# A change to a kernel

A Trainium2 kernel in raw Bass. Each change is traced through the code before it is run; then its result is given, and at the end why.

## The inputs

From the reference program:

~~~python
D_MODEL = 1024
BATCH = 1
SEQ = 256
DEPTH = 1
HEAD_DIM = 64
SB_HEADS = 8
DIL_GROUPS = ((128, 1), (512, 4), (2048, 16))
DIL_HEADS_PER_GROUP = 4
N_DIL_GROUPS = len(DIL_GROUPS)
DIL_HEADS = DIL_HEADS_PER_GROUP * N_DIL_GROUPS
SB_WIDTH = SB_HEADS * HEAD_DIM
DIL_WIDTH = DIL_HEADS * HEAD_DIM
DIL_OUT_WIDTH = DIL_HEADS_PER_GROUP * HEAD_DIM
IN_COLS = 3 * SB_WIDTH + 3 * DIL_WIDTH + 2 * D_MODEL
Q_BLOCK = 128
ROPE_THETA = 10000.0
PEER_HEADS = 8
PEER_NKEYS = 128
PEER_EXPERTS = PEER_NKEYS * PEER_NKEYS
PEER_QDIM = 256
PEER_HALF = PEER_QDIM // 2
PEER_TOPK = 16
PEER_TOKEN_CHUNK = 128
N_MOD = 6
EPS = 1e-6
PLE_DIM = 256
SGU_CHUNK = 128
SGU_GROUPS = 8
SGU_WIDTH = D_MODEL
SGU_GROUP_DIM = SGU_WIDTH // SGU_GROUPS
ATT_HEADS = 16
ATT_WIDTH = ATT_HEADS * HEAD_DIM
MOBA_BLOCK = 256
MOBA_TOPK = 3
Q_CHUNK = 64
REL_BUCKETS = 32
REL_MAX_DIST = 1024
D_FF = 4 * D_MODEL
SPLITS = (SGU_WIDTH, SGU_WIDTH, ATT_WIDTH, ATT_WIDTH, ATT_WIDTH, D_MODEL, D_MODEL)
def setup_inputs(seed=0):
    out = dict(first_inputs(seed))
    for name, value in second_inputs(seed + 1).items():
        if name != "x":
            out[name + "_2"] = value
    return out
def setup_inputs(seed=0):
    import zlib
    import numpy as np
    out = dict(_drawn_inputs(seed))
    spreads = {}
    factors = {'b_ada': 5.446,
     'g_mix': 8.0,
     'g_ffn': 6.124,
     'ln_v_g_2': 4.943,
     'ln_v_b_2': 8.0,
     'norm_ple_g_2': 26.278}
    for name, (base, spread) in spreads.items():
        noise = np.random.default_rng([zlib.crc32(name.encode()), seed]).standard_normal(out[name].shape)
        drawn = base * np.exp(spread * noise) if base else spread * noise
        out[name] = __import__('jax').numpy.asarray(drawn.astype(out[name].dtype))
    for name, factor in factors.items():
        out[name] = (out[name] * factor).astype(out[name].dtype)
    return out
~~~

## The kernel

This version passes the check below. Parts that the changes do not touch are left out, as marked.

~~~python
from contextlib import ExitStack
import numpy as np
import concourse.bass as bass
from concourse import mybir
F32 = mybir.dt.float32
U32 = mybir.dt.uint32
ALU = mybir.AluOpType
ACT = mybir.ActivationFunctionType
AX = mybir.AxisListType
P = 128
T, D = 256, 1024
TT, KC = T // P, D // P
HD = 64
SBW, DILW = 512, 768
SB_PAIRS = SBW // P
# ... lines 16 to 19 left out
NU = TT * NH
DFF = 4096
AH = 16
NBUCK = 32
PLE = 256
EPS = 1e-6
SCALE = HD ** -0.5
GELU_A, GELU_C = 0.044715, float(np.sqrt(2.0 / np.pi))
NEG = -1e30
LOWEST = -3.0e38
# ... lines 30 to 40 stand in the diff
FIRST += [(s, c) for c in range(KC) for s in ("ga", "gb")]
FIRST += [("br0", c) for c in range(KC)]
FIRST += [("out0", c) for c in range(KC)]
FIRST += [("lsv", j) for j in range(SB_PAIRS)] + [("q0", half) for half in (0, 1)]
FIRST += [("ldv", j) for j in range(4)] + [("q1", half) for half in (0, 1)]
FIRST += [("lga", 0), ("lgb", 0)]
GROUPS = [("v0", 4), ("v1", 4), ("bq0", 4), ("bk0", 4), ("bq1", 4), ("bk1", 4), ("va0", 4), ("va1", 4), ("u0", 4), ("u1", 4),
          ("ga0", 4), ("ga1", 4), ("gb0", 4), ("gb1", 4), ("plp", 2), ("wo0", 4), ("wo1", 4)]
GROUPS += [(f"ff1{g}", 4) for g in range(8)] + [("ff20", 16), ("ff21", 16), ("ple0", 4), ("ple1", 4)]
WINDOW = {name: w for w, (name, _) in enumerate(GROUPS)}
# ... lines 51 to 66 left out
SHARED = len(FIRST)
for phase in range(-1, NH):
    u = phase + 3
    if phase in (3, 4):
        what = "br1" if phase == 3 else "out1"
        FIRST += [(what, c) for c in range(3)] + [(f"q{u}", 0), (what, 3), (f"q{u}", 1)] + [(what, c) for c in range(4, KC)]
    elif phase < 3:
        FIRST += late_gates(phase)[2 if phase < 0 else 0:2] + [(f"q{u}", 0), (f"q{u}", 1)] + late_gates(phase)[2:]
    else:
        FIRST += [(f"q{u}", 0), (f"q{u}", 1)]
TURNS = 0
for n in range(LEAD + QUARTERS):
    if n >= LEAD:
        FIRST.append(("w0", n - LEAD))
    if has_turn(n):
        if TURNS // TOPK + NH + 3 < NU and TURNS % TOPK in (5, 7):
            FIRST.append((f"q{TURNS // TOPK + NH + 3}", TURNS % TOPK // 7))
        TURNS += 1
assert TURNS == NH * TOPK
ALONE = len(FIRST)
FIRST += [("w1", n) for n in range(QUARTERS)]
KEPT = {("q8", half): ("q7", half) for half in (0, 1)}
SLOT, BEFORE = {}, {}
loads, held = [0] * RING, [None] * RING
order = list(range(RING))
for n, name in enumerate(FIRST):
    if n == SHARED:
        order = list(range(VR, RING))
    elif n == ALONE:
        order += list(range(VR))
# ... lines 97 to 109 left out
LAST = ((("ple0", 0, 512), ("ple1", 512, 1024)), (("ple0", 0, 512), ("ple1", 512, 768), ("ple1b", 768, 1024)))
# ... lines 111 to 113 left out
    def tick(self):
        self.n += 1
        return self.sem
# ... lines 117 to 123 left out
def build(nc, A, K, out):
    with ExitStack() as ctx:
        def sb(name, shape, dt=F32):
            return ctx.enter_context(nc.sbuf_tensor(name, shape, dt))
        def sem(name):
            return ctx.enter_context(nc.semaphore(name))
        ident = sb("ident", [P, P])
        ones = sb("ones", [P, P])
        eps_cols = sb("eps", [P, 2])
        eps, eps4 = eps_cols[:, 0:1], eps_cols[:, 1:2]
        xT = sb("xT", [P, KC, T])
        hT = sb("hT", [P, KC, T])
        tmp = sb("tmp", [P, KC, T])
        merged = sb("merged", [P, KC, T])
        roots = sb("roots", [P, 2, T])
        rt, rstd = roots[:, 0, :], roots[:, 1, :]
# ... lines 140 to 143 left out
        col = {n: vecT[:, KC * i:KC * (i + 1)] for i, n in enumerate(VECTORS)}
# ... lines 145 to 147 left out
        mod = [modT[:, KC * i:KC * (i + 1)] for i in range(6)]
        gain = sb("gain", [P, 2, KC])
# ... lines 150 to 168 left out
        qs, ks = carve(SB_PAIRS, T), carve(SB_PAIRS, T)
# ... lines 170 to 192 left out
        ada_sum = carve(3, 512)
# ... lines 194 to 252 left out
        ps = {b: None for b in BANKS}
        for b in ("M0", "M1", "SA"):
            ps[b] = ctx.enter_context(nc.psum_tensor(f"ps_{b}", [P, 512], F32))[:, :]
# ... lines 256 to 258 left out
        ps["T0"], ps["T1"] = twin[:, 0:512], twin[:, 512:1024]
        ps["OT"] = ctx.enter_context(nc.psum_tensor("ps_OT", [P, 512], F32))[:, :]
        done = {b: sem(f"done_{b}") for b in BANKS}
        free = {b: sem(f"free_{b}") for b in BANKS}
        claims = {b: 0 for b in BANKS}
        use = {}
# ... lines 265 to 268 left out
        ada_in = [sem(f"ada_in{s}") for s in range(4)]
        ada_used, ada_ready, mod_ready = sem("ada_used"), sem("ada_ready"), sem("mod_ready")
        setup_done, silu_half, silu_ready = sem("setup_done"), sem("silu_half"), sem("silu_ready")
        sq_ready = sem("sq_ready")
        scaled, h_norm1, h_norm2 = sem("scaled"), sem("h_norm1"), sem("h_norm2")
# ... lines 274 to 298 left out
        def last_tanh(lo, hi):
            return z2 if hi <= 512 else sq2[:, lo - 512:hi - 512]
# ... lines 301 to 307 left out
        def produced(name):
            bank, n = use[name]
            return done[bank], n + 1
        def emptied(name):
            bank, n = use[name]
            return free[bank], n + 1
        def released(name):
            return free[use[name][0]]
# ... lines 316 to 318 left out
        def tile_tok(t):
            return slice(t * P, (t + 1) * P)
        @block.tensor
        def _(pe):
            mm = nc.tensor.matmul
            projections = [0]
            def claim(bank, name):
                n = claims[bank]
                claims[bank] += 1
                use[name] = (bank, n)
                if n > 0:
                    pe.wait_ge(free[bank], n)
                return ps[bank]
            def claim_m(name):
                projections[0] += 1
                return claim(f"M{(projections[0] + 1) % 2}", name)
            def finish(m, name):
                m.then_inc(done[use[name][0]], 1)
            def tile(name):
# ... lines 338 to 351 stand in the diff
                    tile(t)
                lo, n = SLOT[tiles[0]][0], len(tiles)
                for c in range(KC):
                    m = mm(bank[:, 0:n * P], hT[:, c, tile_tok(tt)], ring[:, lo:lo + n, c, :],
# ... lines 356 to 371 stand in the diff
                return slice(HD * (hh % 2), HD * (hh % 2) + HD)
            def stick_scores0():
                for j in range(SB_PAIRS):
                    pe.wait_ge(*emptied(("sq", j)))
                    pe.wait_ge(*emptied(("sk", j)))
                banks = claim("SA", ("score0", 0)), claim("S0", ("score0", 1))
                for j in range(SB_PAIRS):
                    for g in range(2):
                        r = head_rows(g)
                        m = mm(banks[g][:, j * P:(j + 1) * P], ks[r, j, 0:P], qs[r, j, 0:P], start=True, stop=True)
                        if j == SB_PAIRS - 1:
                            finish(m, ("score0", g))
            def stick_sums0(g):
                bank = claim(f"T{g}", ("sums0", g))
                pe.wait_ge(stick_sp, g + 1)
                finish(mm(bank, tri, sp[:, g, :], start=True, stop=True), ("sums0", g))
            def stick_out0():
                bank = claim("OT", "stick0")
                pe.wait_ge(*emptied(("sv", 0)))
                for g in range(2):
                    r = head_rows(g)
                    pe.wait_ge(stick_p, g + 1)
                    for j in range(SB_PAIRS):
                        h = 2 * j + g
                        m = mm(bank[r, j * P:(j + 1) * P], vs[:, 0, h * HD:(h + 1) * HD], ez[:, g, j * P:(j + 1) * P],
                               start=True, stop=True)
                finish(m, "stick0")
            def stick_scores1(g):
                r = head_rows(g)
                for b, keys, name in (("S0", 0, "score1k0"), ("S1", 1, "score1k1")):
                    bank = claim(b, (name, g))
                    for j in range(SB_PAIRS):
                        m = mm(bank[:, j * P:(j + 1) * P], ks[r, j, tile_tok(keys)], qs[r, j, P:T], start=True, stop=True)
                    finish(m, (name, g))
            def stick_sums1(g):
                old, new = claim("SA", ("sums1k0", g)), claim("S1", ("sums1k1", g))
                pe.wait_ge(stick_sp, 2 + g + 1)
                mm(old, tri, sp[:, 0, :], start=True, stop=False)
                finish(mm(old, ones[:, :], sp[:, 1, :], start=False, stop=True), ("sums1k0", g))
                finish(mm(new, tri, sp[:, 1, :], start=True, stop=True), ("sums1k1", g))
            def stick_out1(g):
                bank = claim("OT", ("stick1", g))
# ... lines 414 to 416 left out
                for j in range(SB_PAIRS):
                    h = 2 * j + g
                    for keys in range(2):
                        m = mm(bank[r, j * P:(j + 1) * P], vs[:, keys, h * HD:(h + 1) * HD],
                               ez[:, keys, j * P:(j + 1) * P], start=keys == 0, stop=keys == 1)
                finish(m, ("stick1", g))
            def rotate(x):
                for s, kind in enumerate(("dq", "dk")):
                    bank = claim(f"T{s}", ("rot", x, s))
                    pe.wait_ge(*emptied((kind, x)))
                    finish(mm(bank[:, 0:T], rot, raw[:, x % 2, s, :], start=True, stop=True), ("rot", x, s))
            def pair(i, g):
                return DIL_G * i + g
            def dil_scores0(i, h):
                bank = claim(("SA", "S0")[h], ("dil0", i, h))
                pe.wait_ge(roped_ready, pair(i, DIL_G - 1) + 1)
                r = head_rows(h)
                for g in range(DIL_G):
                    x = pair(i, g)
                    m = mm(bank[:, g * P:(g + 1) * P], roped[r, x, 0, 0:P], roped[r, x, 1, 0:P], start=True, stop=True)
                finish(m, ("dil0", i, h))
            def dil_turn0(i, h):
                bank = claim(f"T{h}", ("turn0", i, h))
# ... lines 440 to 442 left out
                finish(m, ("turn0", i, h))
            def dil_out0(i):
                bank = claim("OT", ("dilo0", i))
# ... lines 446 to 503 left out
            def out1(t, k):
                bank = claim_m((f"out{t}", k))
                w = tile((f"out{t}", k))
                for c in range(KC):
                    if k == 0:
                        pe.wait_ge(merged_tile, KC * t + c + 1)
                    m = mm(bank[:, 0:P], w[:, c, :], tile_merged[:, c, :], start=c == 0, stop=c == KC - 1)
                finish(m, (f"out{t}", k))
            def tile_norm(bank, name, nth):
                b = claim(bank, name)
                for c in range(KC):
                    pe.wait_ge(sq_ready, KC * nth + c + 1)
                    m = mm(b[:, 0:P], ones[:, :], squares[:, c, :], start=c == 0, stop=c == KC - 1)
                finish(m, name)
            def norm_part(c):
                pe.wait_ge(sq_ready, KC + c + 1)
                m = mm(ps["SA"][:, 0:P], ones[:, :], squares[:, c, :], start=c == 0, stop=c == KC - 1)
                if c == KC - 1:
                    finish(m, ("norm2", 0))
            def turn_rows(t, half, b):
                bank = claim(b, ("rows", t, half))
                for n in range(4):
                    c = 4 * half + n
                    pe.wait_ge(h_norm2, KC * t + c + 1)
                    m = nc.tensor.transpose(bank[:, n * P:(n + 1) * P], hT[:, c, tile_tok(t)], ident[:, :])
                finish(m, ("rows", t, half))
            def query(u, half):
                t, h = divmod(u, NH)
                name = (f"q{u}", half)
                bank = claim_m(name) if u < NH + 3 else claim("SA", name)
                w = tile(name)
                for c in range(KC):
                    if u in (0, NH) and half == 0:
                        pe.wait_ge(h_norm2, KC * t + c + 1)
                    m = mm(bank[:, 0:P], w[:, c, :], hT[:, c, tile_tok(t)], start=c == 0, stop=c == KC - 1)
                finish(m, (f"q{u}", half))
            def scores(u):
                bank = claim("OT", ("sub", u))
                for half in range(2):
                    pe.wait_ge(*emptied((f"q{u}", half)))
                    m = mm(bank[:, half * NK:(half + 1) * NK], qT[:, 2 * (u % 2) + half, :],
                           keysT[:, 2 * head_of(u) + half, :], start=True, stop=True)
                finish(m, ("sub", u))
            def half_scores(half):
                name = ("sub", 0, half)
                bank = claim(("OT", "T0")[half], name)
                pe.wait_ge(*emptied(("q0", half)))
                finish(mm(bank[:, 0:NK], qT[:, half, :], keysT[:, half, :], start=True, stop=True), name)
            def accumulate(u, k):
# ... lines 553 to 558 left out
                if first:
                    claim("T0", ("y", t, 0))
                    claim("T1", ("y", t, 1))
                pe.wait_ge(diag_ready, i + 1)
                pe.wait_ge(v_in[n % VR], 16 * (n // VR + 1))
                low = mm(twin[:, 0:512], dg[:, i % 8, :], v_ring[n % VR][:, 0:512], start=first, stop=last)
                high = mm(twin[:, 512:1024], dg[:, i % 8, :], v_ring[n % VR][:, 512:1024], start=first, stop=last)
                if last:
                    finish(low, ("y", t, 0))
                    finish(high, ("y", t, 1))
# ... lines 569 to 572 left out
            def turn_x(t, half):
                bank = claim(("S0", "S1")[half], ("xrows", t, half))
                for n in range(4):
                    c = 4 * half + n
                    pe.wait_ge(x_out1, KC * t + c + 1)
                    m = nc.tensor.transpose(bank[:, n * P:(n + 1) * P], xT[:, c, tile_tok(t)], ident[:, :])
                finish(m, ("xrows", t, half))
            def spread_gt2(half):
                bank = claim(("S0", "S1")[half], ("gt2", half))
                pe.wait_ge(diag2_ready, 1)
                m = mm(bank, ones[:, :], gt2_diag[:, 4 * half:4 * half + 4, :], start=True, stop=True)
                finish(m, ("gt2", half))
            pe.wait_ge(setup_done, 3)
            pe.wait_ge(vec_in, 16)
            pe.wait_ge(silu_ready, 1)
            bank = claim("SA", "norm1")
            for c in range(KC):
# ... lines 590 to 605 stand in the diff
            stick_sums0(0)
            stick_sums0(1)
            both_tiles(("dq", 0))
            both_tiles(("dk", 0))
            stick_out0()
            ada_columns(5)
            pe.wait_ge(const2_in, 5 * 16)
            both_tiles(("dq", 1))
            both_tiles(("dk", 1))
            rotate(0)
            both_tiles(("dq", 2))
            both_tiles(("dk", 2))
            rotate(1)
            both_tiles(("dq", 3))
            both_tiles(("dk", 3))
            rotate(2)
            ada_columns(6)
            both_tiles(("dq", 4))
            both_tiles(("dk", 4))
# ... lines 625 to 628 left out
            both_tiles(("dq", 5))
            both_tiles(("dk", 5))
            rotate(4)
            ada_columns(7)
# ... lines 633 to 640 left out
            ada_columns(8)
            for c in range(KC):
# ... lines 643 to 647 left out
                elif c == 2:
                    ada_columns(9)
# ... lines 650 to 655 left out
            for k in range(KC):
                out1(0, k)
                if k == 1:
                    claim("SA", ("norm2", 0))
# ... lines 660 to 662 left out
            ada_columns(10)
            ada_columns(11)
# ... lines 665 to 668 left out
            for half in range(2):
                turn_rows(0, half, f"T{half}")
# ... lines 671 to 674 left out
            values(("lsv", 1), 1, [("lsv", j) for j in range(SB_PAIRS)])
# ... lines 676 to 894 left out
        def last_use(name):
            what, n = name
            if what == "q7":
                return ("q8", n)
            if what == "sv":
                return ("sv", 0)
            if what == "lsv":
                return ("lsv", 1)
            if what == "dv":
                return ("dvA", 0) if n < 4 else ("dvB", 1)
            if what == "ldv":
# ... lines 906 to 908 left out
        def _(eng):
            eng.dma_start(vecT[:, :], K["vecT"]).then_inc(vec_in, 16)
            eng.dma_start(xT[:, :, :].rearrange("p c t -> p (c t)"), A["x"]).then_inc(x_in, 16)
            for dst, n in ((tri, "tri"), (stick_neg, "stick_neg")):
                eng.dma_start(dst, K[n]).then_inc(const_in, 16)
            def source(name):
                what, n = name
                if what in ("sq", "sk", "sv", "lsv"):
                    return w_in_v[:, ("q", "k", "v").index(what[-1]) * SB_PAIRS + n, :]
                if what in ("dq", "dk"):
                    i, g = divmod(n, DIL_G)
                    return w_in_v[:, 12 + 6 * ("dq", "dk").index(what) + 2 * g + i, :]
                if what in ("dv", "ldv"):
                    return w_in_v[:, 24 + n, :]
                if what[-2:] in ("ga", "gb"):
                    return w_in_v[:, 30 + KC * ("ga", "gb").index(what[-2:]) + n, :]
                if what in ("br0", "br1"):
                    return w_br_v[:, n, :]
                if what in ("out0", "out1"):
                    return w_out_v[:, n, :]
                if what in ("w0", "w1"):
                    return w_second_v[:, n, :]
                return w_pq_v[:, 2 * head_of(int(what[1:])) + n, :]
            def first_tiles(lo, hi):
                for name in FIRST[lo:hi]:
                    if name in KEPT:
                        continue
                    slot, _ = SLOT[name]
                    free_slot(name, slot)
                    src = source(name)
                    n = src.shape[1]
                    eng.dma_start(ring[:, slot].rearrange("p c n -> p (c n)")[:, 0:n], src).then_inc(tile_in[slot], 16)
            def free_slot(name, slot):
                held = BEFORE[name]
                if name[0] == "w1" and slot < VR and held[0] != "w1":
                    eng.wait_ge(v_used, rows["PE"])
                    eng.wait_ge(v_added, rows["DVE"])
                elif held is None:
                    return
                elif held[0] in ("w0", "w1") and isinstance(quarter_done[held], int):
                    eng.wait_ge(w_used, quarter_done[held])
                elif held[0] in ("w0", "w1"):
# ... lines 951 to 958 stand in the diff
            eng.dma_start(keysT[:, :, :].rearrange("p a b -> p (a b)"), A["peer_keys"]).then_inc(key_in, 16)
            first_tiles(12, FIRST.index(("q9", 0)))
            eng.wait_ge(*produced(("out1", KC - 1)))
            eng.wait_ge(h_norm2, TT * KC)
            eng.dma_start(sgu_mask, K["sgu_mask"]).then_inc(mask_in, 16)
            eng.dma_start(sguT.rearrange("p a b -> p (a b)"), A["w_sgu_spatial_2"]).then_inc(mask_in, 16)
            eng.dma_start(pT[:, :, :].rearrange("p a b -> p (a b)"), A["p_2"]).then_inc(tables_in, 16)
            eng.dma_start(rel0.rearrange("p a b -> p (a b)"), A["rel0"]).then_inc(tables_in, 16)
            eng.dma_start(bsT, A["b_sgu_spatial_2"]).then_inc(tables_in, 16)
            eng.dma_start(vec_a, A["g_final"].partition_broadcast(P)).then_inc(vec_a_in, 16)
            eng.dma_start(vec_b, A["ln_v_g_2"].partition_broadcast(P)).then_inc(vec_b_in, 16)
            first_tiles(FIRST.index(("q9", 0)), ALONE - 12)
            for n in range(VR):
                first_tiles(ALONE + 4 + n, ALONE + 5 + n)
                first_tiles(ALONE - 12 + n, ALONE - 11 + n)
            first_tiles(ALONE - 4, ALONE + 4)
            eng.wait_ge(u_used, NU * TOPK)
            eng.dma_start(rel1.rearrange("p a b -> p (a b)"), A["rel1"]).then_inc(rel1_in, 16)
            first_tiles(ALONE + RING, len(FIRST))
            eng.wait_ge(o_ready, 2)
# ... lines 979 to 985 stand in the diff
            nc.gpsimd.memset(eps4, 4 * EPS).then_inc(setup_done, 1)
            pool.wait_ge(ada_in[3], 16)
            for ch in range(4, 12):
                if ch < 6:
                    pool.wait_ge(*produced(("ada", ch - 4)))
                else:
                    pool.wait_ge(ada_used, ch - 5)
                pool.dma_start(ada_slots[ch % 2], w_ada_v[ch]).then_inc(ada_in[ch % 2], 16)
            def gather_u(u, k):
# ... lines 995 to 1000 left out
            def gather_v(u, k):
# ... lines 1002 to 1004 left out
                else:
                    for name in reversed(FIRST[:SHARED]):
# ... lines 1007 to 1023 left out
        def _(act):
            st = Steps(act_step)
            F = nc.scalar.activation
            def copy(name, dst, width=T):
                act.wait_ge(*produced(name))
                F(dst, ps[use[name][0]][:, 0:width], ACT.Copy).then_inc(released(name), 1)
            def own():
                act.wait_ge(st.sem, st.now())
            def stick_soft0(g):
# ... lines 1033 to 1037 left out
                F(ez[:, g, :], ez[:, g, :], ACT.Ln, bias=ones[:, 0:1]).then_inc(stick_ln, 1)
# ... lines 1039 to 1041 left out
            def stick_take(name, r, t):
                act.wait_ge(*produced(name))
                F(osb[r, :, tile_tok(t)], ps["OT"][r, :].rearrange("p (j t) -> p j t", t=P), ACT.Copy)\
                    .then_inc(free["OT"], 1)
            def stick_old(g):
                act.wait_ge(*produced(("score1k0", g)))
                F(zm[:, 0, :], ps["S0"], ACT.Copy, scale=SCALE).then_inc(free["S0"], 1)
            def stick_soft1(g):
# ... lines 1050 to 1055 left out
                F(ez, ez, ACT.Ln, bias=ones[:, 0:1]).then_inc(stick_ln, 1)
# ... lines 1057 to 1064 left out
            def dil_scale(t, i, h):
                n = (384, 768)[t]
                act.wait_ge(dil_inv, 4 * t + 2 * i + h + 1)
                F(sd[:, h, 0:n], sd[:, h, 0:n], ACT.Copy, scale=dil_rcp[:, h:h + 1]).then_inc(dil_p, 1)
            def dil_take(t, i):
                act.wait_ge(*produced((f"dilo{t}", i)))
                F(odl[:, i, tile_tok(t)], ps["OT"][:, 0:P], ACT.Copy).then_inc(free["OT"], 1)
            def turned0(i, h):
                copy(("turn0", i, h), pt[:, h, 0:384], 384)
            def turned1(i, h):
                for part in range(2):
                    copy(("turn1", i, h, part), pt[:, h, 384 * part:384 * (part + 1)], 384)
            def tile_squares(t, c):
                F(squares[:, c, :], xT[:, c, tile_tok(t)], ACT.Square).then_inc(sq_ready, 1)
            def tile_root(name, t):
                act.wait_ge(*produced(name))
                F(rt[:, tile_tok(t)], ps[use[name][0]][:, 0:P], ACT.Sqrt, bias=eps, scale=1.0 / D)\
                    .then_inc(released(name), 1)
# ... lines 1083 to 1089 stand in the diff
                copy((f"q{u}", half), qT[:, 2 * (u % 2) + half, :], P)
            def score_take(u):
                act.wait_ge(*produced(("sub", u)))
                F(sub[:, u % 3].rearrange("p a n -> p (a n)"), ps["OT"][:, 0:2 * NK], ACT.Copy).then_inc(free["OT"], 1)
            def gate_expo(u):
                s = u % 2
                act.wait_ge(best_ready, u + 1)
                F(gate_w[:, s, :], best[:, s, :], ACT.Exp, bias=gate_n[:, s, :], accum_out=gate_s[:, s, :])\
                    .then_inc(gate_exp, 1)
            def gelu_tanh(u):
                act.wait_ge(act_arg, u + 1)
                F(act_t[:, u % 2, :], act_b[:, u % 2, :], ACT.Tanh, scale=GELU_C).then_inc(act_tanh, 1)
            def diagonal(u, k):
# ... lines 1103 to 1109 left out
                F(dg[:, i % 8, :], ident[:, :], ACT.Copy, scale=wgt[:, u % 2, k:k + 1]).then_inc(diag_ready, 1)
            def gate_tile(t, s, c, name):
                act.wait_ge(*produced(name))
                F(gate[:, t * KC + c, s, :], ps[use[name][0]][:, 0:P], ACT.Tanh, scale=0.5).then_inc(released(name), 1)
            act.wait_ge(vec_in, 16)
            F(silu_c[:, 0, :], col["c"], ACT.Tanh, scale=0.5).then_inc(silu_half, 1)
            act.wait_ge(setup_done, 3)
            F(warm[:, 0:1], eps, ACT.Sqrt)
            act.wait_ge(x_in, 16)
            for c in range(KC):
# ... lines 1120 to 1141 stand in the diff
            for g in range(2):
                stick_prob0(g)
            dil_raw(0)
            stick_take("stick0", slice(0, P), 0)
            for x in range(1, 5):
                dil_raw(x)
            for h in range(2):
                dil_expo(0, 0, h)
            dil_raw(5)
            for h in range(2):
                dil_scale(0, 0, h)
            copy(("dvA", 0), vd[:, 0, 0:512], 512)
            turned0(0, 0)
            copy(("dvB", 0), vd[:, 0, 512:768])
            turned0(0, 1)
            copy(("dvB", 1), vd[:, 1, 512:768])
            dil_take(0, 0)
            for c in range(KC):
                for s, name in enumerate((("ga", c), ("gb", c))):
# ... lines 1161 to 1177 left out
            for half in range(2):
                query_take(0, half)
                copy(("sub", 0, half), sub[:, 0, half, :], NK)
            for half in range(2):
                copy(("rows", 0, half), h_rows[0][:, half * 512:(half + 1) * 512], 512)
# ... lines 1183 to 1186 left out
            def beside(phase, k):
                at = (phase, k)
                if at == (-1, 1):
                    stick_soft1(0)
                    copy(("lsv", 1), vs[:, 1, :], SBW)
                    copy(("ldvA", 1), vd[:, 1, 0:512], 512)
                elif at == (-1, 6):
                    stick_prob1(0)
                elif at == (-1, 9):
                    stick_take(("stick1", 0), slice(0, HD), 1)
# ... lines 1197 to 1201 left out
                elif at == (0, 5):
                    stick_take(("stick1", 1), slice(HD, P), 1)
# ... lines 1204 to 1272 left out
            def gelu_take(name, t, n):
# ... lines 1274 to 1278 left out
                F(z2, ps[use[(name, t)][0]], ACT.Copy, scale=col2[:, R4:R4 + 1]).then_inc(released((name, t)), 1)
# ... lines 1280 to 1284 left out
            def scaled_copy(name, t, dst):
                act.wait_ge(*produced((name, t)))
                F(dst, ps[use[(name, t)][0]], ACT.Copy, scale=col2[:, R4:R4 + 1]).then_inc(released((name, t)), 1)
            def turned(name, dst):
                act.wait_ge(*produced(name))
                F(dst, ps[use[name][0]].rearrange("p (c t) -> p c t", t=P), ACT.Copy).then_inc(released(name), 1)
# ... lines 1291 to 1304 left out
            def gate_tanh(name, t, n):
# ... lines 1306 to 1310 left out
                F((z2, sq2)[n % 2], ps[use[(name, t)][0]], ACT.Tanh, scale=col2[:, R4H:R4H + 1])\
                    .then_inc(released((name, t)), 1)
# ... lines 1313 to 1316 left out
            def taken(t, w, q):
# ... lines 1318 to 1382 left out
                elif 18 <= w <= 25 and q == 0:
# ... lines 1384 to 1386 left out
                    F((z2, sq2)[g % 2], ps[use[name][0]], ACT.Relu).then_inc(released(name), 1)
                elif 18 <= w <= 25 and q == 3:
# ... lines 1389 to 1391 left out
                    F(ffT[:, 4 * g:4 * g + 4, :], ps[use[name][0]].rearrange("p (c t) -> p c t", t=P), ACT.Square)\
                        .then_inc(released(name), 1)
# ... lines 1394 to 1421 left out
            def ple_tanh(t, part):
                name, lo, hi = LAST[t][part]
                act.wait_ge(r6_ready, t + 1)
                act.wait_ge(*produced((name, t)))
                F(last_tanh(lo, hi), ps[use[(name, t)][0]][:, 0:hi - lo], ACT.Tanh, scale=col2[:, R6H:R6H + 1])\
                    .then_inc(released((name, t)), 1)
                act.wait_ge(*emptied((name, t)))
                act.sem_inc(ple_th, 1)
            def last_squares(t, part):
                _, lo, hi = LAST[t][part]
                act.wait_ge(x_ple, 2 * t + part + 1)
                square_sum(t, x_tok[:, t, lo:hi], v_att[:, 1, lo:hi], X7_SQ + part).then_inc(last_sq, 1)
            def second_block(t, step):
# ... lines 1435 to 1442 left out
                for w, (name, count) in enumerate(GROUPS):
# ... lines 1444 to 1457 left out
                F(half_of(o_tok, 0), half_of(o_tok, 0), ACT.Copy, scale=col2[:, R7:R7 + 1]).then_inc(st.tick(), 1)
# ... lines 1459 to 1479 left out
            def no_step():
                pass
            second_block(0, gather_step)
            second_block(1, no_step)
        @block.vector
        def _(dve):
            st = Steps(dve_step)
            V = nc.vector
            def own():
# ... lines 1489 to 1499 stand in the diff
                        m = V.tensor_scalar(a, w, silu_c[:, 1, 0:1], None, ALU.mult)
                    else:
                        own()
                        m = V.scalar_tensor_tensor(a, w, silu_c[:, 1, c:c + 1], a, ALU.mult, ALU.add)
                    if c < KC - 1:
                        m.then_inc(st.tick(), 1)
                m.then_inc(ada_ready, 1)
                if ch >= 4:
                    dve.wait_ge(ada_ready, ch + 1)
                    dve.sem_inc(ada_used, 1)
            def ada_bias(ch):
                bank = ps[use[("ada", ch)][0]]
                dve.wait_ge(*produced(("ada", ch)))
                V.tensor_tensor(modT[:, 4 * ch:4 * ch + 4], bank[:, 0:4], b_ada_col[:, 4 * ch:4 * ch + 4], ALU.add)\
                    .then_inc(released(("ada", ch)), 1)
                dve.wait_ge(*emptied(("ada", ch)))
                dve.sem_inc(mod_ready, 1)
            def masked(n):
                return stick_neg.unsqueeze(1).broadcast_to([P, n, P])
            def heads(ap):
                return ap.rearrange("p (h t) -> p h t", t=P)
            def stick_mask0(g):
                dve.wait_ge(*produced(("score0", g)))
                V.scalar_tensor_tensor(heads(zm[:, g, :]), heads(ps[use[("score0", g)][0]]), SCALE, masked(4), ALU.mult, ALU.add)\
                    .then_inc(released(("score0", g)), 1)
# ... lines 1525 to 1529 left out
            def stick_less0(g):
                dve.wait_ge(*produced(("sums0", g)))
                V.tensor_tensor(zm[:, g, :], zm[:, g, :], ps[f"T{g}"], ALU.subtract).then_inc(released(("sums0", g)), 1)
                dve.wait_ge(*emptied(("sums0", g)))
                dve.sem_inc(stick_d, 1)
            def stick_mask1(g):
# ... lines 1536 to 1538 left out
                V.scalar_tensor_tensor(heads(zm[:, 1, :]), heads(ps["S1"]), SCALE, masked(4), ALU.mult, ALU.add)\
                    .then_inc(released(("score1k1", g)), 1)
# ... lines 1541 to 1545 left out
            def stick_less1(g):
                dve.wait_ge(*produced(("sums1k0", g)))
                V.tensor_tensor(zm[:, 0, :], zm[:, 0, :], ps["SA"], ALU.subtract).then_inc(released(("sums1k0", g)), 1)
                dve.wait_ge(*produced(("sums1k1", g)))
                V.tensor_tensor(zm[:, 1, :], zm[:, 1, :], ps["S1"], ALU.subtract).then_inc(released(("sums1k1", g)), 1)
# ... lines 1551 to 1553 left out
            def turn_pair(x):
                if x > 0:
                    dve.wait_ge(roped_ready, x)
                for s in range(2):
                    dve.wait_ge(*produced(("rot", x, s)))
                    V.tensor_tensor(rope_b[:, s, :], ps[f"T{s}"][:, 0:T], sinT, ALU.mult).then_inc(free[f"T{s}"], 1)
                V.tensor_tensor(rope_a, raw[:, x % 2], cosT.unsqueeze(1).broadcast_to([P, 2, T]), ALU.mult)\
# ... lines 1561 to 1565 left out
            def dil_mask0(i, h):
                bank = ps[use[("dil0", i, h)][0]]
                dve.wait_ge(*produced(("dil0", i, h)))
                V.scalar_tensor_tensor(sd[:, h, 0:384], bank[:, 0:384], SCALE, dil_neg[:, 0:384], ALU.mult, ALU.add)\
                    .then_inc(released(("dil0", i, h)), 1)
                dve.wait_ge(*emptied(("dil0", i, h)))
                V.tensor_reduce(dil_neg_max[:, h:h + 1], sd[:, h, 0:384], AX.X, ALU.max, negate=True).then_inc(dil_max, 1)
            def dil_mask1(i, h):
                for part, (name, lo, hi) in enumerate((("dil1a", 0, 512), ("dil1b", 512, 768))):
                    dve.wait_ge(*produced((name, i, h)))
                    V.scalar_tensor_tensor(sd[:, h, lo:hi], ps[f"S{part}"][:, 0:hi - lo], SCALE,
                                           dil_neg[:, 384 + lo:384 + hi], ALU.mult, ALU.add)\
                        .then_inc(released((name, i, h)), 1)
# ... lines 1579 to 1584 left out
            def merge(t, c):
# ... lines 1586 to 1591 left out
                V.scalar_tensor_tensor(b, gate[:, t * KC + c].rearrange("p a n -> p (a n)"), 1.0, bank[:, 0:2 * P],
                                       ALU.add, ALU.mult).then_inc(released((f"br{t}", c)), 1)
                dve.wait_ge(*emptied((f"br{t}", c)))
                V.tensor_tensor(tile_merged[:, c, :], b[:, 0:P], b[:, P:2 * P], ALU.add).then_inc(merged_tile, 1)
            def out1_update(t, k):
# ... lines 1597 to 1599 left out
                V.scalar_tensor_tensor(xs, bank[:, 0:P], half_gt1[:, k:k + 1], xs, ALU.mult, ALU.add)\
                    .then_inc(released((f"out{t}", k)), 1)
                dve.wait_ge(*emptied((f"out{t}", k)))
                dve.sem_inc(x_out1, 1)
            def tile_inverse(name, t):
                dve.wait_ge(*emptied(name))
                V.reciprocal(rstd[:, tile_tok(t)], rt[:, tile_tok(t)]).then_inc(st.tick(), 1)
                own()
            def tile_scale(t):
                tile_inverse(("norm2", t), t)
                for half in range(2):
                    cs = slice(4 * half, 4 * half + 4)
                    V.tensor_tensor(squares[:, cs, :], xT[:, cs, tile_tok(t)],
                                    rstd[:, tile_tok(t)].unsqueeze(1).broadcast_to([P, 4, P]), ALU.mult).then_inc(scaled, 1)
# ... lines 1614 to 1629 left out
            def route_best(u):
                own()
                V.tensor_copy(i16f, i16).then_inc(st.tick(), 1)
                V.tensor_tensor(cand, s16[:, 0, :].unsqueeze(2).broadcast_to([P, TOPK, TOPK]),
                                s16[:, 1, :].unsqueeze(1).broadcast_to([P, TOPK, TOPK]), ALU.add).then_inc(st.tick(), 1)
                top16(best[:, u % 2, :], pos, cand.rearrange("p a b -> p (a b)"), cand_w)
            def route_index(u):
# ... lines 1637 to 1643 left out
                V.tensor_tensor(hot, pos_f.rearrange("p a k -> p (a k)").unsqueeze(2).broadcast_to([P, 2 * TOPK, TOPK]),
                                iota.unsqueeze(1).broadcast_to([P, 2 * TOPK, TOPK]), ALU.is_equal).then_inc(st.tick(), 1)
                own()
                for half in range(2):
                    part = hot[:, half * TOPK:(half + 1) * TOPK, :]
                    V.tensor_tensor(part, part, i16f[:, half, :].unsqueeze(1).broadcast_to([P, TOPK, TOPK]), ALU.mult)\
# ... lines 1650 to 1684 left out
                    .then_inc(st.tick(), 1)
                dve.wait_ge(act_tanh, u + 1)
                V.scalar_tensor_tensor(act_a[:, s, :], act_t[:, s, :], 1.0, x, ALU.add, ALU.mult).then_inc(st.tick(), 1)
                own()
                V.tensor_tensor(wgt[:, s, :], act_a[:, s, :], gate_w[:, s, :], ALU.mult).then_inc(wgt_ready, 1)
            dve.wait_ge(silu_half, 1)
            V.tensor_scalar(silu_c[:, 0, :], silu_c[:, 0, :], 0.5, 0.5, ALU.mult, ALU.add).then_inc(st.tick(), 1)
            own()
            V.tensor_tensor(silu_c[:, 1, :], silu_c[:, 0, :], col["c"], ALU.mult).then_inc(silu_ready, 1)
            dve.wait_ge(silu_ready, 1)
# ... lines 1695 to 1711 stand in the diff
            for g in range(2):
                stick_mask0(g)
            for g in range(2):
                stick_soft0(g)
            for g in range(2):
                stick_less0(g)
            ada_chunk(5)
            ada_bias(5)
            dve.wait_ge(const2_in, 5 * 16)
            turn_pair(0)
            ada_chunk(6)
            turn_pair(1)
            turn_pair(2)
            ada_bias(6)
            ada_chunk(7)
# ... lines 1727 to 1733 left out
            ada_bias(7)
            ada_chunk(8)
            turn_pair(5)
            ada_bias(8)
            ada_chunk(9)
# ... lines 1739 to 1742 left out
            ada_bias(9)
            ada_chunk(10)
            ada_chunk(11)
            V.scalar_tensor_tensor(gain[:, 1, :], mod[4], 1.0, col["g_ffn"], ALU.add, ALU.mult).then_inc(st.tick(), 1)
            V.tensor_scalar(half_gt1[:, :], mod[2], 0.5, None, ALU.mult).then_inc(st.tick(), 1)
# ... lines 1748 to 1753 left out
            ada_bias(10)
            ada_bias(11)
# ... lines 1756 to 1841 left out
            def residual(t):
# ... lines 1843 to 1847 left out
                for half in range(2):
                    name = ("y", t, half)
                    dve.wait_ge(*produced(name))
                    V.tensor_tensor(half_of(product, half), ps[use[name][0]], half_of(gt2_row, half), ALU.mult)\
                        .then_inc(released(name), 1)
# ... lines 1853 to 1862 left out
            def turned(name, dst, gains):
                dve.wait_ge(*produced(name))
                V.tensor_tensor(dst, ps[use[name][0]].rearrange("p (c t) -> p c t", t=P),
                                gains.unsqueeze(2).broadcast_to([P, 4, P]), ALU.mult).then_inc(released(name), 1)
            def half_turned(name, t, half, dst, gains):
                cs = slice(4 * half, 4 * half + 4)
# ... lines 1869 to 1902 left out
            def second_soft(t, a):
# ... lines 1904 to 1907 left out
                for g in range(2):
                    name = ("s", t, a, g)
                    dve.wait_ge(*produced(name))
                    V.scalar_tensor_tensor(s[:, 2 * g * W:2 * (g + 1) * W].rearrange("p (j k) -> p j k", k=W),
                                           ps[use[name][0]][:, 0:2 * W].rearrange("p (j k) -> p j k", k=W), SCALE,
                                           table[:, 4 * a + g:4 * a + g + 3:2, :], ALU.mult, ALU.add)\
                        .then_inc(released(name), 1)
# ... lines 1915 to 1921 left out
            def second_take(t, a):
# ... lines 1923 to 1925 left out
                V.tensor_tensor(y_b[:, a * 256:(a + 1) * 256].rearrange("p (h d) -> p h d", d=HD),
                                ps["SA"][:, 0:256].rearrange("p (h d) -> p h d", d=HD),
                                soft_inv[:, 4 * a:4 * a + 4].unsqueeze(2).broadcast_to([P, 4, HD]), ALU.mult)\
                    .then_inc(released(name), 1)
            def mix_take(t, half):
# ... lines 1931 to 1937 left out
                m.then_inc(released(name), 1)
# ... lines 1939 to 1951 left out
            def out2_add(t, half):
# ... lines 1953 to 1955 left out
                V.scalar_tensor_tensor(xs, ps[use[name][0]], 0.25, xs, ALU.mult, ALU.add).then_inc(released(name), 1)
# ... lines 1957 to 1965 left out
            def ff2_add(t, half):
# ... lines 1967 to 1970 left out
                V.scalar_tensor_tensor(xs, ps[use[name][0]], c2(R5), xs, ALU.mult, ALU.add).then_inc(released(name), 1)
                dve.wait_ge(*emptied(name))
                dve.sem_inc(x_ff2, 1)
            def ple_add(t, part):
                _, lo, hi = LAST[t][part]
                th, xs = last_tanh(lo, hi), x_tok[:, t, lo:hi]
                dve.wait_ge(ple_th, 2 * t + part + 1)
                dve.wait_ge(*emptied((f"plp{lo // 512}", t)))
                V.scalar_tensor_tensor(th, th, 1.0, ple[:, lo:hi], ALU.add, ALU.mult).then_inc(st.tick(), 1)
# ... lines 1980 to 2053 left out
            def second_block(t, step):
# ... lines 2055 to 2073 left out
                for part in range(1, len(LAST[t])):
                    ple_add(t, part)
                    if part == len(LAST[t]) - 1:
                        _, lo, hi = LAST[t][part]
# ... lines 2078 to 2111 left out
    half = HD // 2
# ... lines 2113 to 2123 left out
    before = np.where(p[:, None] < p[None, :], 0, NEG)
# ... lines 2125 to 2194 left out
~~~

## The check

Each version is built for the chip and then run in the instruction-level simulator with its race detector on. The run must end, and the outputs must be finite and agree with the reference within bounds. A version can fail by a data race, a semaphore race, a deadlock, NaN or inf, wrong values, a read of memory that it has not written, or a refusal by the build. The simulator fills memory that was never written with NaN and refuses most reads of bytes that still belong to an earlier tile.

## Change 1, to the kernel above

~~~diff
--- before.py
+++ after.py
@@ -30,11 +30,14 @@
 RING = 12
 EARLY = 6
 UR, VR = 6, 8
-BY_TENSOR = (2, 2, 1, 1) + 8 * (0,)
+BY_TENSOR = (2, 1, 2, 2) + 8 * (0,)
+CHUNKS = (0, 2, 1, 3) + tuple(range(4, 12))
+NTH = {ch: n for n, ch in enumerate(CHUNKS)}
 ARENA = 28964
 BANKS = ("M0", "M1", "SA", "S0", "S1", "T0", "T1", "OT")
 VECTORS = ("c", "g_mix", "g_ffn", "g_final", "norm_mix_g_2", "norm_ffn_g_2", "norm_ple_g_2", "norm_final_g_2")
-FIRST = [(s, j) for lo in (0, 2) for j in (lo, lo + 1) for s in ("sq", "sk")]
+STICKS = [(s, j) for lo in (0, 2) for s in ("sq", "sk") for j in (lo, lo + 1)]
+FIRST = list(STICKS)
 FIRST += [("sv", j) for j in range(SB_PAIRS)]
 FIRST += [(s, x) for x in range(6) for s in ("dq", "dk")]
 FIRST += [("dv", j) for j in range(6)]
@@ -338,14 +341,24 @@
                 slot, landed = SLOT[name]
                 pe.wait_ge(tile_in[slot], landed)
                 return ring[:, slot]
-            def both_tiles(name, fresh=False):
+            def both_tiles(name):
                 bank = claim_m(name)
                 w = tile(name)
                 for c in range(KC):
-                    if fresh:
-                        pe.wait_ge(h_norm1, c + 1)
                     m = mm(bank[:, 0:T], w[:, c, :], hT[:, c, :], start=c == 0, stop=c == KC - 1)
                 finish(m, name)
+            def stick_half(i, half):
+                name, b, lo = STICKS[i], ("M0", "M1", "T0", "T1")[i // 2], i % 2 * T
+                if half == i % 2 == 0:
+                    claims[b] += 1
+                use[name] = (b, claims[b] - 1)
+                w = tile(name)
+                for c in range(4 * half, 4 * half + 4):
+                    if i == 0:
+                        pe.wait_ge(h_norm1, c + 1)
+                    m = mm(ps[b][:, lo:lo + T], w[:, c, :], hT[:, c, :], start=i % 2 == c == 0, stop=i % 2 == 1 and c == KC - 1)
+                if half == i % 2 == 1:
+                    finish(m, name)
             def values(name, tt, tiles):
                 bank = claim_m(name)
                 for t in tiles:
@@ -356,16 +369,16 @@
                            start=c == 0, stop=c == KC - 1)
                 finish(m, name)
             def ada_columns(ch):
-                bank = claim("S0" if ch in (0, 2, 10) else "S1", ("ada", ch))
+                bank = claim("S0" if ch in (0, 1, 10) else "S1", ("ada", ch))
                 if ch < 4:
                     pe.wait_ge(ada_in[ch], 16)
                     for b in range(BY_TENSOR[ch]):
                         for c in range(KC):
                             mm(bank[:, b:b + 1], ada_slots[ch][:, c, b * P:(b + 1) * P], silu_c[:, 1, c:c + 1],
                                start=c == 0, stop=c == KC - 1)
-                pe.wait_ge(ada_ready, ch + 1)
+                pe.wait_ge(ada_ready, NTH[ch] + 1)
                 for b in range(BY_TENSOR[ch], 4):
-                    m = mm(bank[:, b:b + 1], ada_sum[:, ch % 3, b * P:(b + 1) * P], ones[:, 0:1],
+                    m = mm(bank[:, b:b + 1], ada_sum[:, NTH[ch] % 3, b * P:(b + 1) * P], ones[:, 0:1],
                            start=True, stop=True)
                 finish(m, ("ada", ch))
             def head_rows(hh):
@@ -590,16 +603,17 @@
                 pe.wait_ge(sq_ready, c + 1)
                 m = mm(bank[:, 0:T], ones[:, :], tmp[:, c, :], start=c == 0, stop=c == KC - 1)
             finish(m, "norm1")
-            for ch in range(4):
-                ada_columns(ch)
-            both_tiles(("sq", 0), fresh=True)
-            for name in (("sk", 0), ("sq", 1), ("sk", 1)):
-                both_tiles(name)
-            both_tiles(("sq", 2))
-            both_tiles(("sk", 2))
-            ada_columns(4)
-            both_tiles(("sq", 3))
-            both_tiles(("sk", 3))
+            ada_columns(0)
+            ada_columns(2)
+            for i in range(len(STICKS)):
+                stick_half(i, 0)
+                if i == 4:
+                    ada_columns(1)
+            ada_columns(3)
+            for i in range(len(STICKS)):
+                stick_half(i, 1)
+                if i == 5:
+                    ada_columns(4)
             pe.wait_ge(const_in, 2 * 16)
             stick_scores0()
             values(("sv", 0), 0, [("sv", j) for j in range(SB_PAIRS)])
@@ -951,8 +965,12 @@
                     eng.wait_ge(*produced(quarter_done[held]))
                 else:
                     eng.wait_ge(*produced(last_use(held)))
+            eng.wait_ge(ada_in[2], 16)
+            first_tiles(0, 3)
+            eng.wait_ge(ada_in[1], 16)
+            first_tiles(3, 6)
             eng.wait_ge(ada_in[3], 16)
-            first_tiles(0, 12)
+            first_tiles(6, 12)
             for dst, n in ((rot, "rot"), (cosT, "cos"), (sinT, "sin"), (dil_neg, "dil_neg"), (iota, "iota")):
                 eng.dma_start(dst, K[n]).then_inc(const2_in, 16)
             eng.dma_start(ident[:, :], K["ident"]).then_inc(ident_in, 16)
@@ -979,7 +997,7 @@
             eng.dma_start(out[0, tile_tok(1), 512:1024], o_tok[:, 512:1024]).then_inc(out_done, 16)
         @block.gpsimd
         def _(pool):
-            for ch in range(4):
+            for ch in CHUNKS[:4]:
                 pool.dma_start(ada_slots[ch], w_ada_v[ch]).then_inc(ada_in[ch], 16)
             nc.gpsimd.memset(ones[:, :], 1.0).then_inc(setup_done, 1)
             nc.gpsimd.memset(eps, EPS).then_inc(setup_done, 1)
@@ -1083,7 +1101,7 @@
             def tile_shift(t):
                 for c in range(KC):
                     if c % 4 == 0:
-                        act.wait_ge(scaled, 2 * t + 1 + c // 4 + 1)
+                        act.wait_ge(scaled, 2 + 2 * t + c // 4 + 1)
                     F(hT[:, c, tile_tok(t)], squares[:, c, :], ACT.Identity, bias=mod[3][:, c:c + 1],
                       scale=gain[:, 1, c:c + 1]).then_inc(h_norm2, 1)
             def query_take(u, half):
@@ -1120,22 +1138,20 @@
                 F(tmp[:, c, :], xT[:, c, :], ACT.Square).then_inc(sq_ready, 1)
             act.wait_ge(*produced("norm1"))
             F(rt[:, :], ps["SA"][:, 0:T], ACT.Sqrt, bias=eps, scale=1.0 / D).then_inc(free["SA"], 1)
-            act.wait_ge(scaled, 1)
             for c in range(KC):
+                if c % 4 == 0:
+                    act.wait_ge(scaled, c // 4 + 1)
                 F(hT[:, c, :], tmp[:, c, :], ACT.Identity, bias=mod[0][:, c:c + 1], scale=gain[:, 0, c:c + 1])\
                     .then_inc(h_norm1, 1)
-            def pair_take(j):
-                copy(("sq", j), qs[:, j, :])
-                copy(("sk", j), ks[:, j, :])
+            def stick_copy(i):
+                copy(STICKS[i], (qs, ks)[i // 2 % 2][:, i // 4 * 2:i // 4 * 2 + 2, :].rearrange("p j t -> p (j t)"), 2 * T)
             def dil_raw(x):
                 if x > 1:
                     act.wait_ge(roped_ready, x - 1)
                 copy(("dq", x), raw[:, x % 2, 0, :])
                 copy(("dk", x), raw[:, x % 2, 1, :])
-            pair_take(0)
-            pair_take(1)
-            pair_take(2)
-            pair_take(3)
+            for i in range(0, len(STICKS), 2):
+                stick_copy(i)
             for g in range(2):
                 stick_soft0(g)
             copy(("sv", 0), vs[:, 0, :], SBW)
@@ -1489,11 +1505,11 @@
                 dve.wait_ge(st.sem, st.now())
             def ada_chunk(ch):
                 lo = BY_TENSOR[ch] * P
-                a = ada_sum[:, ch % 3, lo:]
+                a = ada_sum[:, NTH[ch] % 3, lo:]
                 slot = ada_slots[ch if ch < 4 else ch % 2]
                 dve.wait_ge(ada_in[ch if ch < 4 else ch % 2], 16 if ch < 4 else 16 * (ch // 2))
-                if ch >= 3:
-                    dve.wait_ge(mod_ready, ch - 2)
+                if NTH[ch] >= 3:
+                    dve.wait_ge(mod_ready, NTH[ch] - 2)
                 for c in range(KC):
                     w = slot[:, c, lo:]
                     if c == 0:
@@ -1695,17 +1711,27 @@
             ada_chunk(0)
             dve.wait_ge(*emptied("norm1"))
             V.reciprocal(rstd[:, :], rt[:, :]).then_inc(st.tick(), 1)
+            def norm_half(half):
+                cs = slice(4 * half, 4 * half + 4)
+                V.tensor_tensor(tmp[:, cs, :], xT[:, cs, :], rstd[:, :].unsqueeze(1).broadcast_to([P, 4, T]), ALU.mult)\
+                    .then_inc(st.tick(), 1)
+            def gain_half(half):
+                cs = slice(4 * half, 4 * half + 4)
+                own()
+                V.scalar_tensor_tensor(gain[:, 0, cs], mod[1][:, cs], 1.0, col["g_mix"][:, cs], ALU.add, ALU.mult)\
+                    .then_inc(scaled, 1)
+            ada_chunk(2)
+            own()
+            norm_half(0)
+            ada_bias(0)
+            ada_bias(2)
+            gain_half(0)
+            norm_half(1)
             ada_chunk(1)
-            own()
-            V.tensor_tensor(tmp[:, :, :], xT[:, :, :], rstd[:, :].unsqueeze(1).broadcast_to([P, KC, T]), ALU.mult)\
-                .then_inc(st.tick(), 1)
-            ada_bias(0)
-            ada_chunk(2)
             ada_bias(1)
             ada_chunk(3)
-            ada_bias(2)
             ada_bias(3)
-            V.scalar_tensor_tensor(gain[:, 0, :], mod[1], 1.0, col["g_mix"], ALU.add, ALU.mult).then_inc(scaled, 1)
+            gain_half(1)
             dve.wait_ge(const_in, 2 * 16)
             ada_chunk(4)
             ada_bias(4)
~~~

### Trace

1. Hunks in order.
- Constants: `BY_TENSOR` for chunks 1, 2, 3 becomes 1, 2, 2. `CHUNKS` = (0,2,1,3,4..11) and its inverse `NTH` are new. `FIRST` begins sq0, sq1, sk0, sk1, sq2, sq3, sk2, sk3.
- PE: `both_tiles` loses `fresh`. `stick_half` puts two projections in each of M0, M1, T0, T1. `ada_columns` uses S0 for 0, 1, 10 and indexes `ada_ready` and `ada_sum` by `NTH`. The opening schedule is rewritten.
- Sync: ring tiles load in three pieces behind `ada_in[2]`, `[1]`, `[3]`.
- Pool: the first four ada loads follow `CHUNKS`.
- ACT: `tile_shift` thresholds on `scaled` rise by one. hT waits on `scaled` per half. `stick_copy` moves 512 columns.
- DVE: `ada_chunk` uses `NTH`. The norm and gain are split into halves.

2. Which modT columns does each half need? `mod[i]` is columns 8i to 8i+7, and `ada_bias(ch)` writes 4ch to 4ch+3. `mod[0][0:4]` is chunk 0 and `mod[1][0:4]` is columns 8 to 11, chunk 2. The second halves are chunks 1 and 3. `gain_half(0)` follows biases 0 and 2, and `gain_half(1)` follows 1 and 3. Each bias waits on its own `emptied`, so its write is complete before the next DVE instruction. The split matches.

3. Does `scaled` cover tmp too? `gain_half` begins with `own()`, which waits for every tick, `norm_half` included. `scaled`=1 therefore implies tmp 0..3, gain 0..3 and mod[0] 0..3. `norm_half(1)` writes tmp 4..7 while ACT reads tmp 0..3, which is disjoint. The reciprocal ticks before the `own()` that precedes `norm_half(0)`. PE's norm1 reads of tmp ended before `emptied("norm1")`. `scaled`=2 gives the rest.

4. `scaled` now reaches 2 before `tile_scale`, which adds two per tile. Tile 0 needs 3 and 4: `2+0+0+1`=3, `2+0+1+1`=4. Tile 1 needs 5 and 6, and the formula gives those. The printed waiter agrees.

5. `ada_sum` slots: the order 0, 2, 1, 3, 4, 5 takes slots 0, 1, 2, 0, 1, 2. Chunk 3 waits `mod_ready`≥1 (bias 0, slot 0). Chunk 4 waits ≥2, the second bias being 2 (slot 1). Chunk 5 waits ≥3, the third being bias 1 (slot 2). Each previous reader is finished. PE waits `ada_ready` at 1, 2, 3, 4, 5 for chunks 0, 2, 1, 3, 4, the order in which DVE increments it.

6. Ada input slots: Pool refills slot 0 for chunk 4 after `produced(("ada",0))` = done S0≥1, and slot 1 for chunk 5 after `produced(("ada",1))`. The latter was claimed second on S0, so done S0≥2. That finish sits behind PE's reads of slot 1 and behind `ada_ready`≥3, DVE's end of chunk 1. Can the two loads on `ada_in[1]` mix? The second is issued only after PE passed `ada_in[1]`≥16, so the full first 16 had arrived. Sync's wait at 16 can be met only by the first load. Slot 0 and its wait at 32 for chunk 4 are the same kind.

7. Banks S0 and S1: chunk 0 is S0 n=0, chunk 2 S1 n=0, chunk 1 S0 n=1 (waits free≥1, bias 0), chunk 3 S1 n=1 (bias 2), chunk 4 S1 n=2 (free≥2, bias 3). S0 stands at 2 claims before `score0`. No reader meets a writer.

8. `stick_half` flags. `half == i % 2 == 0` holds for even i in half 0, so M0, M1, T0, T1 each go to claims 1 and `use` gives n=0. M0: i=0, c=0 has `start` true; i=1 at columns 256..511 has `start=False`. Does i=1 add to stale data? The Trainium skill's PSUM page says `first_mm` clears the bits of the whole 2 KiB bank over the written quadrants, and a later matmul overwrites where the bit is clear. Thus i=1, c=0 overwrites and c=1..3 accumulate. Could half 1 lose its sums? Ada columns in S0 and S1 and the stick halves of the other banks run in between, none with a start in this bank, and half 1 has no start since c≥4. i=4..7 do the same in T0 and T1. Both groups keep disjoint columns, 256+256 = 512. The single stop is at i odd, c=7; that page says `last_mm` has no observable effect.

9. No free wait stands before these banks: norm1 used SA, and each is at its first use. `finish` fires at half 1, odd i, with done=1; PE completes in order, so both projections are in. ACT's `copy(STICKS[0])` waits done M0≥1 and takes 512 columns into qs[:,0:2]; i=2 goes to ks 0:2, i=4 to qs 2:4, i=6 to ks 2:4. That matches columns 0 and 256 of each bank. Only one free increment follows per bank.

10. Later claims: `values(("sv",0))` is the first `claim_m`, M0 as before since eight claims had kept the parity, and waits free M0≥1, given by `stick_copy(0)`. `sums0` claims T0 and T1 with n=1 and waits free≥1, given by copies 4 and 6. `stick_scores0` waits `emptied` on all eight names, free≥1 each.

11. Ring: indices 0..7 follow PE's order and sv stays at 8..11, so its contiguous slots are untouched. All twelve are first fills. Each weight tile is read in both halves. A refill of an sq or sk slot waits on `produced(last_use(...))`, done after odd i in half 1, behind the even tile's last read too. The tail of `last_use` is left out; its printed branches do not catch sq or sk.

12. Is there a cycle? DVE does chunk 0, reciprocal, chunk 2, norm half 0, bias 0, bias 2. PE's `ada_columns(0)` and `(2)` need only `ada_ready` 1 and 2. Then `scaled` 1 and h_norm1 1..4 let half 0 run. At i=4, PE needs `ada_ready` 3, which DVE reaches without PE. Bias 1, chunk 3, `ada_columns(3)`, bias 3 and `scaled` 2 follow, then h_norm1 5..8 for i=0 half 1. Chunk 4 needs `const_in` and slot 0's load, both independent of half 1. Sync's waits rest on Pool loads that wait for nobody. It drains.

13. Chunk widths: PE covers columns b below `BY_TENSOR`, DVE `lo` upwards: 1+3 for chunk 1, 2+2 elsewhere. All four columns are written.

14. The riskiest new access is the startless group in the upper half of each stick bank, closed by the even tile's bank-wide start and disjoint columns. Hidden users of `scaled` or memory aliases of the slots cannot be checked; no printed line shows a fault. The forecast is a pass.

Verdict before the run: it passes the check (chance of passing: 87 in 100).

### Result

The version passed the check. It also gave the right result on a Trainium2 chip.

## Why change 1 passed

A near version failed with a data race:

~~~text
PsumBankConflict: PSUM bank conflict (core 0): PE WRITE(ps_M0) and the earlier Activation READ(ps_M0) both use PSUM bank 0, partitions 0-31, and nothing orders them: the earlier instruction is Activation instruction #20 and engine PE is only synchronized with Activation instructions through #19.
Prior Instruction I-7150 : ACT Activation wait:S[done_M0]>=1 out=[dt.float32@arena_set+4096:[[28964, 128], [1, 256]]] in=[dt.float32@ps_M0_set:[[512, 128], [1, 256]], 0, 1, 0] func=ActivationFunctionType.Copy  update:S[free_M0]++1
[cut]
~~~

From that version to this one:

~~~diff
--- before.py
+++ after.py
@@ -37,5 +37,5 @@
 BANKS = ("M0", "M1", "SA", "S0", "S1", "T0", "T1", "OT")
 VECTORS = ("c", "g_mix", "g_ffn", "g_final", "norm_mix_g_2", "norm_ffn_g_2", "norm_ple_g_2", "norm_final_g_2")
-STICKS = [(s, j) for j in range(SB_PAIRS) for s in ("sq", "sk")]
+STICKS = [(s, j) for lo in (0, 2) for s in ("sq", "sk") for j in (lo, lo + 1)]
 FIRST = list(STICKS)
 FIRST += [("sv", j) for j in range(SB_PAIRS)]
@@ -349,15 +349,14 @@
                 finish(m, name)
             def stick_half(i, half):
-                name, b = STICKS[i], ("M0", "M1", "T0", "T1")[i % 4]
-                if half == 0:
-                    use[name] = (b, claims[b])
+                name, b, lo = STICKS[i], ("M0", "M1", "T0", "T1")[i // 2], i % 2 * T
+                if half == i % 2 == 0:
                     claims[b] += 1
-                lo = i // 4 * T
+                use[name] = (b, claims[b] - 1)
                 w = tile(name)
                 for c in range(4 * half, 4 * half + 4):
                     if i == 0:
                         pe.wait_ge(h_norm1, c + 1)
-                    m = mm(ps[b][:, lo:lo + T], w[:, c, :], hT[:, c, :], start=i < 4 and c == 0, stop=c == KC - 1)
-                if half == 1:
+                    m = mm(ps[b][:, lo:lo + T], w[:, c, :], hT[:, c, :], start=i % 2 == c == 0, stop=i % 2 == 1 and c == KC - 1)
+                if half == i % 2 == 1:
                     finish(m, name)
             def values(name, tt, tiles):
@@ -1146,8 +1145,5 @@
                     .then_inc(h_norm1, 1)
             def stick_copy(i):
-                what, j = STICKS[i]
-                lo = i // 4 * T
-                act.wait_ge(*produced(STICKS[i]))
-                F((qs, ks)[i % 2][:, j, :], ps[use[STICKS[i]][0]][:, lo:lo + T], ACT.Copy).then_inc(released(STICKS[i]), 1)
+                copy(STICKS[i], (qs, ks)[i // 2 % 2][:, i // 4 * 2:i // 4 * 2 + 2, :].rearrange("p j t -> p (j t)"), 2 * T)
             def dil_raw(x):
                 if x > 1:
@@ -1155,5 +1151,5 @@
                 copy(("dq", x), raw[:, x % 2, 0, :])
                 copy(("dk", x), raw[:, x % 2, 1, :])
-            for i in range(len(STICKS)):
+            for i in range(0, len(STICKS), 2):
                 stick_copy(i)
             for g in range(2):
~~~

The place most likely to break is a PSUM bank shared by two projections. The PSUM skill page says TensorE and ScalarE must not use one bank and quadrant at once, even at disjoint columns.

In the near version `i % 4` put tiles 0 and 4 in M0. `if half == 1:` finished each separately, so tile 0's finish raised done_M0 to 1 and ACT read 256 columns. PE then wrote tile 4's second half into M0 without waiting for free_M0. Counting ACT from 1 gives two setup activations, eight squares, the root and eight hT writes, 19 in all. Number 20 is thus the first stick copy, and PE had synchronized only through `h_norm1`. The message names the pair of accesses; the PE tile is likely tile 4.

Here `i // 2` puts consecutive tiles in one bank, and `if half == i % 2 == 1:` finishes only after the odd tile. One copy of `2 * T` columns waits for that, and PE's next claim of the bank waits for its free. `start=i % 2 == c == 0` clears the bank's bits once, by the skill page's rule, before the odd tile accumulates in its own columns.

The trace in hindsight. The forecast was right. Step 9 decided it: one finish after the odd tile and one free per bank; step 8 settled the start flag and step 10 the later claims.

Step 12 is false in "which DVE reaches without PE": DVE first passes `ada_bias(0)` and `ada_bias(2)`, which wait on PE's chunks 0 and 2. PE has already issued those, so no cycle results. Step 13 is false in "2+2 elsewhere": `BY_TENSOR` is 0 for chunks 4 to 11, so they split 0+4.

Step 11 rested on left-out slot code and the left-out end of `last_use`, and step 14 left hidden `scaled` users and aliases open. The pass found no fault there in the simulator, and the separate chip run gave the right result.

To carry over. When two accumulation groups are packed into disjoint columns of one PSUM bank on the same quadrants and each is split in time, check that the reader's semaphore rises only after the last write to the whole bank, or that PE waits for the reader's free before it writes there again, and that no group but the first issued there carries the start flag.
